# A change to a kernel

A Trainium2 kernel in Tile for eight cores. Each change is traced through the code before it is run; then its result is given, and at the end why.

## The inputs

From the reference program:

~~~python
D_MODEL = 1024
BATCH = 1
SEQ = 1024
DEPTH = 1
GRID_W = 64
N_HEADS = 8
HEAD_DIM = 64
ATTN_W = N_HEADS * HEAD_DIM
NA_WIN_H = 8
NA_WIN_W = 16
SSM_W = 512
SSM_GROUP = 16
SSM_GROUPS = SSM_W // SSM_GROUP
SSM_STATE = 64
N_DIR = 2
DT_MIN = 1e-3
DT_MAX = 1e-1
LAMBDA_RE_MAX = -1e-4
N_BRANCH = 2
IN_COLS = 3 * ATTN_W + SSM_W + N_BRANCH * D_MODEL
D_FF = 2816
PLE_DIM = 256
RMS_EPS = 1e-6
kernel_name = "hybrid_natten_s5_macaron_block"
~~~

The reference program's inputs, by name, type and shape, before any split over the cores:

~~~text
x: bfloat16 [1, 1024, 1024]
p: bfloat16 [1, 1, 1024, 256]
ffn1_norm: bfloat16 [1, 1024]
ffn1_w_gate: bfloat16 [1, 1024, 2816]
ffn1_w_up: bfloat16 [1, 1024, 2816]
ffn1_w_down: bfloat16 [1, 2816, 1024]
mix_norm: bfloat16 [1, 1024]
w_in: bfloat16 [1, 1024, 4096]
na_rpb: bfloat16 [1, 8, 15, 31]
ssm_lam_re: bfloat16 [1, 2, 32, 64]
ssm_lam_im: bfloat16 [1, 2, 32, 64]
ssm_log_dt: bfloat16 [1, 2, 32]
ssm_b_re: bfloat16 [1, 2, 32, 64, 16]
ssm_b_im: bfloat16 [1, 2, 32, 64, 16]
ssm_c_re: bfloat16 [1, 2, 32, 16, 64]
ssm_c_im: bfloat16 [1, 2, 32, 16, 64]
ssm_d: bfloat16 [1, 512]
ssm_glu_w: bfloat16 [1, 512, 512]
ssm_glu_b: bfloat16 [1, 512]
w_attn_out: bfloat16 [1, 512, 1024]
w_ssm_out: bfloat16 [1, 512, 1024]
w_out: bfloat16 [1, 1024, 1024]
ffn2_norm: bfloat16 [1, 1024]
ffn2_w_gate: bfloat16 [1, 1024, 2816]
ffn2_w_up: bfloat16 [1, 1024, 2816]
ffn2_w_down: bfloat16 [1, 2816, 1024]
ple_norm: bfloat16 [1, 1024]
ple_w_gate: bfloat16 [1, 1024, 1024]
ple_w_proj: bfloat16 [1, 256, 1024]
final_norm: bfloat16 [1024]
~~~

## The kernel

This version passes the check below. Parts that the changes do not touch are left out, as marked.

~~~python
import math
import numpy as np
from concourse import bass, mybir
from concourse.libnrt import (
    PhysicalAddress,
    get_dma_mask_from_physical,
    logical_to_physical_core_id,
)
BF = mybir.dt.bfloat16
FH = mybir.dt.float16
F32 = mybir.dt.float32
AF = mybir.ActivationFunctionType
ALU = mybir.AluOpType
AX = mybir.AxisListType
ALL8 = ("core_a", "core_b", "hbm")
PAIR = ("core_a", "core_b")
GROUPS = [list(range(8))]
NODE = 128
D = 1024
FT = 11
EPS = 1e-6
TWO_PI = 2.0 * math.pi
MAGIC = 12582912.0
def input_shard_spec():
    s = {
        "x": (None, PAIR, None),
# ... lines 27 to 31 left out
    for f in ("ffn1", "ffn2"):
        s[f + "_w_gate"] = (None, None, "hbm")
        s[f + "_w_up"] = (None, None, "hbm")
        s[f + "_w_down"] = (None, "hbm", None)
    for n in ("lam_re", "lam_im"):
        s["ssm_" + n] = (None, None, ALL8, None)
    for n in ("b_re", "b_im", "c_re", "c_im"):
        s["ssm_" + n] = (None, None, ALL8, None, None)
    return s
def _mask_table():
    t = np.full((64, 15, 64), -1e30, np.float32)
    for c in range(64):
        st = min(max(c - 8, 0), 48)
        t[c, :, st:st + 16] = 0.0
    return np.ascontiguousarray(t[::-1]).reshape(64, 960)
class K:
    def __init__(self, tc, ins, outs):
        self.tc, self.nc, self.ins, self.out = tc, tc.nc, ins, outs[0]
    def pair_send(self, dst, src):
        tc = self.tc
        with tc.collective(replica_groups=GROUPS, shared_outs=[dst], sems=1, alternate_barrier_sems=True) as cc:
            for arm in tc.SwitchCoreId([mybir.EngineType.Pool], n=NODE):
                ps = arm.pa.phys
                peer = PhysicalAddress.from_phys(ps ^ 1)
                cc.remote_dma(
                    dst, src, remote_sem=cc.sems[0], pid=peer.pnc, routing_id=peer.rid,
                    dma_engine_mask=get_dma_mask_from_physical(ps, ps ^ 1),
                )
            cc.wait_inc(cc.sems[0], 16, acquire=[dst])
    def root_gather(self, every, mine):
        tc = self.tc
        with tc.collective(replica_groups=GROUPS, shared_outs=[every[:]], sems=1,
                           alternate_barrier_sems=True) as cc:
            for arm in tc.SwitchCoreId([mybir.EngineType.Pool], n=NODE):
# ... lines 66 to 71 left out
                if r == 0:
                    inc = sum(get_dma_mask_from_physical(p, phys[0]).bit_count() for p in phys)
                    cc.wait_inc(cc.sems[0], inc, acquire=[every[:]])
    def rstd(self, h, name):
        nc = self.nc
        junk = self.work.tile([128, D], BF, name="junk", tag="junk")
        ss = self.small.tile([128, 1], F32, name=f"ss_{name}")
        nc.scalar.activation(junk[:], h, AF.Square, accum_out=ss[:])
        ms = self.small.tile([128, 1], F32, name=f"ms_{name}")
        nc.gpsimd.tensor_scalar(ms[:], ss[:], 1.0 / D, EPS, ALU.mult, ALU.add)
        r = self.small.tile([128, 1], F32, name=f"rstd_{name}")
        nc.gpsimd.tensor_tensor(r[:], ms[:], self.mhalf[:], ALU.pow)
        return r
    def transpose8(self, dst3, src, gain=None):
        nc = self.nc
        dt = src.dtype
        tp = self.ps_t.tile([128, 8, 128], dt, name="tp", tag="tp")
        for k in range(8):
            nc.tensor.transpose(tp[:, k, :], src[:, k * 128:(k + 1) * 128],
                                (self.ident if dt == BF else self.identh)[:])
        for q in range(2):
            sl = slice(q * 4, q * 4 + 4)
            if gain is None:
                if q == 0:
                    nc.vector.tensor_copy(dst3[:, sl, :], tp[:, sl, :])
                else:
                    nc.scalar.copy(dst3[:, sl, :], tp[:, sl, :])
            else:
                nc.vector.tensor_tensor(
                    dst3[:, sl, :], tp[:, sl, :],
                    gain[:, sl].unsqueeze(2).to_broadcast([128, 4, 128]), ALU.mult)
    def norm_T(self, h, gain, dst3, name):
        nc = self.nc
        r = self.rstd(h, name)
        hs = self.work.tile([128, D], FH, name="hs", tag="hs")
        nc.vector.tensor_scalar(hs[:], h, r[:], None, ALU.mult)
        self.transpose8(dst3, hs, gain)
    CHUNKS = ((0, 2), (2, 5), (5, 8), (8, 11))
    def load_gu(self, f, chunks):
        nc = self.nc
        g = self.ins[f + "_w_gate"][0].rearrange("(k p) c -> p k c", p=128)
        u = self.ins[f + "_w_up"][0].rearrange("(k p) c -> p k c", p=128)
        gu = {}
        for a, b in chunks:
            n, off = (b - a) * 128, 4096 * a
            for j, src in ((0, g), (1, u)):
                t = self.arA.tile([128, 8, n], BF, name=f"{f}_{j}_{a}", offset=off + 16 * n * j)
                nc.sync.dma_start(out=t[:], in_=src[:, :, a * 128:b * 128])
                for i in range(a, b):
                    gu[j, i] = t[:, :, (i - a) * 128:(i - a + 1) * 128]
        return gu
    def load_down(self, f):
        nc = self.nc
        d = self.ins[f + "_w_down"][0].rearrange("(k p) c -> p k c", p=128)
        wd = self.arB.tile([128, FT, D], BF, name=f"{f}_d", offset=0)
        for a, b in ((0, 6), (6, 11)):
            nc.sync.dma_start(out=wd[:, a:b, :], in_=d[:, a:b, :])
        return wd
    def ffn(self, w, xT, recv):
        nc = self.nc
        gu, wd = w
        hT = self.work.tile([128, FT, 2, 128], BF, name="hT", tag="hT")
        for f in range(FT):
            ps = self.ps_a.tile([128, 2, 256], F32, name="gu", tag="a")
# ... lines 136 to 139 left out
            sil = self.work.tile([128, 256], F32, name="sil", tag="sil", bufs=2)
# ... lines 141 to 143 left out
        send = self.work.tile([128, D], BF, name="send", tag="send")
        for side in (1, 0):
            ps = self.ps_b.tile([128, D], F32, name="dn", tag="b")
# ... lines 147 to 156 left out
    def finish_ffn(self, ps, recv, res, name):
        nc = self.nc
        xr = self.work.tile([128, D], F32, name="xr", tag="xr")
        nc.vector.scalar_tensor_tensor(xr[:], recv[:], 0.5, res, ALU.mult, ALU.add)
        h = self.keep.tile([128, D], F32, name=name, tag="h", bufs=2)
        for n in range(2):
            ns = slice(n * 512, n * 512 + 512)
            nc.vector.scalar_tensor_tensor(h[:, ns], ps[:, ns], 0.5, xr[:, ns], ALU.mult, ALU.add)
        return h
    def ssm_load(self):
        ins, sp, eng = self.ins, self.ssm, self.nc.sync
        lamraw = sp.tile([8, 2, 64], BF, name="lamraw")
        for j, n in ((0, "ssm_lam_re"), (1, "ssm_lam_im")):
            eng.dma_start(out=lamraw[:, j, :], in_=ins[n][0].rearrange("d g p -> (d g) p"))
        ldt = sp.tile([128, 8], BF, name="ldt")
        eng.dma_start(out=ldt[:], in_=ins["ssm_log_dt"][0].rearrange("d g -> (d g)").partition_broadcast(128))
        craw = sp.tile([128, 2, 64], BF, name="craw")
        for j, n in ((0, "ssm_c_re"), (1, "ssm_c_im")):
            eng.dma_start(out=craw[:, j, :], in_=ins[n][0].rearrange("d g o p -> (d g o) p"))
        bnat = self.work.tile([8, 2, 1024], BF, name="bnat", tag="xr")
        for j, n in ((0, "ssm_b_re"), (1, "ssm_b_im")):
            eng.dma_start(out=bnat[:, j, :], in_=ins[n][0].rearrange("d g p i -> (d g) (p i)"))
        dn = sp.tile([4, 16], BF, name="dn")
        eng.dma_start(out=dn[:], in_=ins["ssm_d"][0].rearrange("(g i) -> g i", i=16))
        self.ssm_raw = (lamraw, ldt, craw, bnat, dn)
    def ssm_prepare(self):
        nc, ins, keep = self.nc, self.ins, self.keep
        sp = self.ssm
        V, G = nc.vector, nc.gpsimd
        lamraw, ldt, craw, bnat, dn = self.ssm_raw
        idb = self.ident
        f2 = lambda t: t.rearrange("p a b -> p (a b)")
        tl = self.ps_t.tile([128, 8, 128], BF, name="tpl", tag="tp")
# ... lines 190 to 193 left out
        lam = sp.tile([128, 2, 8], F32, name="lam")
        V.tensor_copy(lam[:], tl[:, 0:2, 0:8])
        dt_ = self.ps_t.tile([128, 8, 128], BF, name="tpd", tag="tp")
        d8 = sp.tile([4, 8, 16], BF, name="d8")
        V.tensor_copy(d8[:], dn[:].unsqueeze(1).to_broadcast([4, 8, 16]))
        nc.tensor.transpose(dt_[:, 0, 0:4], f2(d8[:]), idb[0:4, 0:4])
        dcol = sp.tile([128, 4], F32, name="dcol")
        V.tensor_copy(dcol[:], dt_[:, 0, 0:4])
        tb = self.ps_t.tile([128, 16, 8], BF, name="tpb", tag="tp")
        bv = bnat[:].rearrange("r j (p i) -> r i j p", i=16)
        for i in range(16):
            for j in range(2):
                nc.tensor.transpose(tb[j * 64:j * 64 + 64, i, :], bv[:, i, j, :], idb[0:8, 0:8])
        Y1 = sp.tile([128, 8, 16], F32, name="Y1")
        V.tensor_copy(Y1[:], tb[:].rearrange("p i d -> p d i"))
        Y1b = sp.tile([128, 8, 16], BF, name="Y1b")
        V.tensor_copy(Y1b[:], tb[:].rearrange("p i d -> p d i"))
        tcx = self.ps_t.tile([128, 8, 128], BF, name="tpc", tag="tp")
        nc.tensor.transpose(tcx[:, 0, :], f2(craw[:]), idb[:])
        cT = sp.tile([128, 128], BF, name="cT")
        V.tensor_copy(cT[:], tcx[:, 0, :])
        swap = sp.tile([128, 2, 64], BF, name="swapm")
        V.tensor_copy(swap[:, 0, :], idb[:, 64:128])
        V.tensor_copy(swap[:, 1, :], idb[:, 0:64])
        sw = self.ps_b.tile([128, 2, 128], F32, name="sw", tag="b")
        nc.tensor.matmul(sw[:, 0, :], lhsT=f2(swap[:]), rhs=cT[:], start=True, stop=True)
        nc.tensor.matmul(sw[:, 1, :], lhsT=f2(swap[:]), rhs=f2(Y1b[:]), start=True, stop=True)
        X1 = sp.tile([128, 8, 16], F32, name="X1")
        X2 = sp.tile([128, 8, 16], F32, name="X2")
        Y2 = sp.tile([128, 8, 16], F32, name="Y2")
# ... lines 224 to 227 left out
        def T(shape=(128, 8), dt=F32):
            n_[0] += 1
            return sp.tile(list(shape), dt, name=f"sp{n_[0]}")
# ... lines 231 to 255 left out
        rc = T()
# ... lines 257 to 260 left out
        E = T((128, 2, 9, 8))
        P = T((128, 2, 9, 8))
# ... lines 263 to 269 left out
        for q in range(2):
            V.tensor_tensor(P[:, q, 1, :], E[:, q, 1, :], mag[:], ALU.mult)
        def cmul(dst_re, dst_im, ar, ai, br, bi, shape):
            t1, t2, t3, t4 = T(shape), T(shape), T(shape), T(shape)
            V.tensor_tensor(t1[:], ar, br, ALU.mult)
            V.tensor_tensor(t2[:], ai, bi, ALU.mult)
            V.tensor_tensor(dst_re, t1[:], t2[:], ALU.subtract)
            V.tensor_tensor(t3[:], ar, bi, ALU.mult)
            V.tensor_tensor(t4[:], ai, br, ALU.mult)
            V.tensor_tensor(dst_im, t3[:], t4[:], ALU.add)
# ... lines 280 to 298 left out
        b16 = lambda t: t.unsqueeze(2).to_broadcast([128, 8, 16])
        def lin(a, ca, b, cb, op):
            o, t1, t2 = T((128, 8, 16)), T((128, 8, 16)), T((128, 8, 16))
            V.tensor_tensor(t1[:], a[:], b16(ca[:]), ALU.mult)
            V.tensor_tensor(t2[:], b[:], b16(cb[:]), ALU.mult)
            V.tensor_tensor(o[:], t1[:], t2[:], op)
            return o
        BB1 = lin(Y1, cr, Y2, ci, ALU.add)
        BB2 = lin(Y2, cr, Y1, ci, ALU.subtract)
        big = lambda nm, dt=F32: sp.tile([128, 8, 9, 16], dt, name=nm)
        CL1, CL2, VB = big("CL1", BF), big("CL2", BF), sp.tile([128, 8, 8, 16], BF, name="VB")
        CLr = sp.tile([128, 4, 8, 16], BF, name="CLr")
        Pk = lambda q, d: P[:, q].rearrange("p k d -> p d k")[:, d * 4:d * 4 + 4, :]
        w1 = sp.tile([128, 4, 9, 16], F32, name="w1", tag="u1")
        w2 = sp.tile([128, 4, 9, 16], F32, name="w2", tag="u2")
# ... lines 314 to 331 left out
        CM1 = keep.tile([128, 8, 8, 16], BF, name="CM1")
        CM2 = keep.tile([128, 8, 8, 16], BF, name="CM2")
# ... lines 334 to 337 left out
        Z = sp.tile([128, 8, 240], BF, name="Z")
        V.memset(Z[:], 0.0)
        V.tensor_copy(Z[:, :, 112:128], BB1[:])
        TZ = keep.tile([128, 4, 128], BF, name="TZ")
        tz = self.ps_a.tile([128, 4, 128], F32, name="tz", tag="a")
        for g in range(4):
            for s in range(8):
                nc.tensor.matmul(tz[:, g, s * 16:128], lhsT=Z[:, g, 112 - 16 * s:240 - 16 * s],
                                 rhs=CL1[:, g, 0:8 - s, :], start=s == 0, stop=False)
            for s in range(8):
                nc.tensor.matmul(tz[:, g, 0:(s + 1) * 16], lhsT=Z[:, 4 + g, 112 - 16 * s:240 - 16 * s],
                                 rhs=CLr[:, g, 7 - s:8, :], start=False, stop=s == 7)
        for g in range(4):
            V.scalar_tensor_tensor(TZ[:, g, :], self.ident[:], dcol[:, g:g + 1], tz[:, g, :],
                                   ALU.mult, ALU.add)
        VM = keep.tile([128, 8, 128], BF, name="VM")
        VMS = keep.tile([128, 8, 128], BF, name="VMS")
        tv = self.ps_t.tile([128, 8, 128], BF, name="tpv", tag="tp")
        for k in range(8):
            nc.tensor.transpose(tv[:, k, :], VB[:, k].rearrange("p a b -> p (a b)"), self.ident[:])
        nc.scalar.copy(VM[:], tv[:])
        V.tensor_copy(VMS[:, :, 0:64], tv[:, :, 64:128])
        V.tensor_scalar(VMS[:, :, 64:128], tv[:, :, 0:64], -1.0, None, ALU.mult)
        CS = sp.tile([128, 2, 8, 128], F32, name="CS")
        V.memset(CS[:, 0, :, 0:1], 1.0)
# ... lines 363 to 367 left out
        u1 = sp.tile([128, 2, 8, 64], F32, name="u1", tag="u1")
        u2 = sp.tile([128, 2, 8, 64], F32, name="u2", tag="u2")
# ... lines 370 to 385 left out
        A8 = keep.tile([128, 8, 128], F32, name="A8")
        G.tensor_copy(A8[:], mag8[:].unsqueeze(2).to_broadcast([128, 8, 128]))
        G.memset(A8[:, :, 0:1], 0.0)
        CSb = keep.tile([128, 2, 8, 128], BF, name="CSb")
        G.tensor_copy(CSb[:], CS[:])
        self.ssm_m = (CM1, CM2, TZ, VM, VMS, CSb, A8)
    def run(self):
        tc, nc, ins = self.tc, self.nc, self.ins
        from contextlib import ExitStack
        with ExitStack() as st:
            pool = lambda name, bufs=1, **kw: st.enter_context(tc.tile_pool(name=name, bufs=bufs, **kw))
# ... lines 397 to 401 left out
            PS = bass.MemoryType.PSUM
            self.ps_a = ps_a = pool("psa", 2, space=PS)
            self.ps_b = ps_b = pool("psb", 2, space=PS)
            self.ps_t = ps_t = pool("pst", 2, space=PS)
            ssm_pool = tc.tile_pool(name="ssm", bufs=1)
            self.ssm = ssm_pool.__enter__()
            pid = nc.partition_id()
            own = (pid % 2) * 128
            xo = keep.tile([128, 2, D], BF, name="xo", tag="xo")
            nc.sync.dma_start(out=xo[:, 0, :], in_=ins["x"][0][bass.ds(own, 128), :])
            nc.sync.dma_start(out=xo[:, 1, :], in_=ins["x"][0][bass.ds(128 - own, 128), :])
            id_np = np.eye(128, dtype=np.float32)
            idd = nc.inline_tensor(id_np, name="c_ident")
            self.ident = keep.tile([128, 128], BF, name="ident")
            nc.gpsimd.dma_start(out=self.ident[:], in_=idd[:])
            self.identh = keep.tile([128, 128], FH, name="identh")
            nc.vector.tensor_copy(self.identh[:], self.ident[:])
            flipd = nc.inline_tensor(np.ascontiguousarray(np.eye(64, dtype=np.float32)[::-1]), name="c_flip")
            flip = keep.tile([64, 64], BF, name="flip")
            nc.gpsimd.dma_start(out=flip[:], in_=flipd[:])
            self.mhalf = small.tile([128, 1], F32, name="mhalf")
            nc.vector.memset(self.mhalf[:], -0.5)
            self.sgn_pm = small.tile([128, 1], F32, name="sgn_pm")
            nc.vector.memset(self.sgn_pm[0:64], 1.0)
            nc.vector.memset(self.sgn_pm[64:128], -1.0)
            self.sgn_mp = small.tile([128, 1], F32, name="sgn_mp")
            nc.vector.memset(self.sgn_mp[0:64], -1.0)
            nc.vector.memset(self.sgn_mp[64:128], 1.0)
            graw = work.tile([36, 128], BF, name="graw", tag="pt")
# ... lines 431 to 434 left out
            tg_ = ps_t.tile([128, 36], BF, name="tgain", tag="tp")
            nc.tensor.transpose(tg_[:], graw[:], self.ident[0:36, 0:36])
            gains = keep.tile([128, 36], F32, name="gains")
            nc.vector.tensor_copy(gains[:], tg_[:])
            g1, gm, g2, gp = (gains[:, 8 * i:8 * i + 8] for i in range(4))
            hglub = keep.tile([128, 4], F32, name="hglub")
            nc.vector.tensor_scalar(hglub[:], gains[:, 32:36], 0.5, None, ALU.mult)
            gu1 = self.load_gu("ffn1", self.CHUNKS[:1])
            self.ssm_load()
            gu1 |= self.load_gu("ffn1", self.CHUNKS[1:])
            w1 = gu1, self.load_down("ffn1")
            T64 = keep.tile([64, 15, 64], BF, name="T64", tag="T64")
            maskd = nc.inline_tensor(_mask_table(), name="c_mask")
            mask = work.tile([64, 960], BF, name="mask", tag="hT")
            nc.gpsimd.dma_start(out=mask[:], in_=maskd[:])
            padd = nc.dram_tensor("rpbpad", [15, 160], BF)
            zrow = self.ssm.tile([15, 160], BF, name="zrow")
            nc.vector.memset(zrow[:], 0.0)
            nc.gpsimd.dma_start(out=zrow[:, 64:95], in_=ins["na_rpb"][0][0])
            nc.gpsimd.dma_start(out=padd[:], in_=zrow[:])
            braw = work.tile([64, 15, 64], BF, name="biasraw", tag="send")
            src = bass.AP(padd, 16, [[1, 64], [160, 15], [1, 64]])
            nc.gpsimd.dma_start(out=braw[:], in_=src)
            nc.vector.tensor_tensor(T64[:].rearrange("p a b -> p (a b)"),
                                    braw[:].rearrange("p a b -> p (a b)"), mask[:], ALU.add)
            xT = work.tile([128, 2, 8, 128], FH, name="xT", tag="xT")
            for s in range(2):
                self.norm_T(xo[:, s, :], g1, xT[:, s], f"x{s}")
            with tc.high_priority(offset=-400):
                self.ssm_prepare()
            ssm_pool.__exit__(None, None, None)
            late = st.enter_context(tc.tile_pool(name="late", bufs=1, reuse_waits="tile"))
            recv1 = keep.tile([128, D], BF, name="recv1", tag="recv")
            ps = self.ffn(w1, xT, recv1)
            wq = wpool.tile([128, 8, 4, 64], BF, name="wq")
# ... lines 470 to 472 left out
            wgt = wpool.tile([128, 8, 2048], BF, name="wgt", tag="wgt")
# ... lines 474 to 476 left out
            def load_k(name, kt, cols, tag):
                t = late.tile([128, kt, cols], BF, name=name, tag=tag)
                nc.sync.dma_start(out=t[:], in_=ins[name][0].rearrange("(k p) c -> p k c", p=128))
                return t
# ... lines 481 to 485 left out
            uT = work.tile([128, 8, 128], FH, name="uT", tag="uT")
            self.norm_T(h1[:], gm, uT, "m")
            uall = arB.tile([128, 8, 8, 128], FH, name="uall", offset=0)
            with tc.collective(replica_groups=GROUPS, shared_outs=[uall[:]], sems=1) as cc:
                n = cc.remote_dma_broadcast_einops(
                    uall[:].rearrange("p r k t -> p r (k t)"), uT[:].rearrange("p k t -> p (k t)"),
                    remote_sem=cc.sems[0], repeat="R p f -> S p R f")
                cc.wait_inc(cc.sems[0], n, acquire=[uall[:]])
            gu2 = self.load_gu("ffn2", self.CHUNKS[:2])
            tg = work.tile([128, 2048], BF, name="tg", tag="xT")
            for n in range(4):
                ps = ps_a.tile([128, 512], F32, name="gps", tag="a")
# ... lines 498 to 501 left out
            qv = arB.tile([128, 1024], FH, name="qv", offset=16384)
            qT, vT = qv, qv
            kT = arB.tile([64, 1024], FH, name="kT", offset=18432)
            sP = arB.tile([64, 8, 128], BF, name="sP", offset=20480)
            for n in range(2):
                ns = slice(n * 512, n * 512 + 512)
                for j in range(2):
                    ps = ps_a.tile([128, 512], F32, name="qps", tag="a")
# ... lines 510 to 513 left out
                    if j == 0:
                        nc.scalar.mul(qT[0:64, ns], ps[0:64, :], 0.125)
                        nc.vector.tensor_copy(kT[:, ns], ps[64:128, :])
                    else:
                        nc.vector.tensor_copy(sP[:, :, n * 64:(n + 1) * 64],
                                              ps[0:64, :].rearrange("p (c t) -> p t c", t=8))
                        nc.scalar.copy(vT[64:128, ns], ps[64:128, :])
            U = keep.tile([128, 4, 128], BF, name="U")
            sd = nc.dram_tensor("s_scratch", [64, 1024], BF)
# ... lines 523 to 526 left out
            va = keep.tile([128, 8, 64], FH, name="va")
            vo = keep.tile([128, 7, 64], FH, name="vo")
            tv = ps_t.tile([128, 16, 64], FH, name="tpv2", tag="tp")
            for j in range(8):
                nc.tensor.transpose(tv[:, j, :], vT[64:128, j * 128:(j + 1) * 128],
                                    self.identh[64:128, 64:128])
            for j in range(7):
                nc.tensor.transpose(tv[:, 8 + j, :], vT[64:128, 64 + j * 128:192 + j * 128],
                                    self.identh[64:128, 64:128])
            nc.vector.tensor_copy(va[:], tv[:, 0:8, :])
            nc.vector.tensor_copy(vo[:], tv[:, 8:15, :])
            att = late.tile([128, 8, 64], BF, name="att")
            idb = self.ident
            for b in range(8):
                S = ps_a.tile([128, 512], F32, name="S", tag="a")
                rows = []
                for hf in range(2):
                    r = 2 * b + hf
                    rs = min(max(r - 4, 0), 8)
                    rows.append(rs)
                    hp = slice(hf * 64, hf * 64 + 64)
                    nc.tensor.matmul(S[hp, :], lhsT=qT[0:64, r * 64:(r + 1) * 64],
                                     rhs=kT[:, rs * 64:rs * 64 + 512], start=True, stop=False)
                    nc.tensor.matmul(S[hp, :], lhsT=flip[:],
                                     rhs=T64[:].rearrange("p a b -> p (a b)")[:, (7 + rs - r) * 64:(15 + rs - r) * 64],
                                     start=False, stop=True)
                mx = small.tile([128, 1], F32, name="mx", bufs=2)
                nc.vector.tensor_reduce(mx[:], S[:], AX.X, ALU.max, negate=True)
                P = arA.tile([128, 512], FH, name=f"P{b}", offset=32768 + 1024 * (b % 2))
                sm = small.tile([128, 1], F32, name="sm", bufs=2)
                nc.scalar.activation(P[:], S[:], AF.Exp, bias=mx[:], accum_out=sm[:])
                rc = small.tile([128, 1], F32, name="rc", bufs=2)
                nc.vector.reciprocal(rc[:], sm[:])
                tp = ps_t.tile([128, 4, 128], FH, name="tpP", tag="tp")
                for j in range(4):
                    nc.tensor.transpose(tp[:, j, :], P[:, j * 128:(j + 1) * 128], self.identh[:])
                PT = arA.tile([128, 4, 128], FH, name=f"PT{b}", offset=34816 + 1024 * (b % 2))
                if b % 2:
                    nc.scalar.copy(PT[:], tp[:])
                else:
                    nc.vector.tensor_copy(PT[:], tp[:])
                O = ps_b.tile([128, 64], F32, name="O", tag="b")
                for hf in range(2):
                    rs = rows[hf]
                    hp = slice(hf * 64, hf * 64 + 64)
                    for j in range(4):
                        vv = va[:, rs // 2 + j, :] if rs % 2 == 0 else vo[:, rs // 2 + j, :]
                        nc.tensor.matmul(O[hp, :], lhsT=PT[:, j, hp], rhs=vv, start=j == 0, stop=j == 3)
                nc.vector.tensor_scalar(att[:, b, :], O[:], rc[:], None, ALU.mult)
            attr = late.tile([128, 8, 64], BF, name="attr")
            with tc.collective(replica_groups=GROUPS, shared_outs=[attr[:]], sems=1) as cc:
                n = cc.remote_dma_broadcast_einops(attr[:], att[:], remote_sem=cc.sems[0],
                                                   rearrange="R P S F -> S P R F")
                cc.wait_inc(cc.sems[0], n, acquire=[attr[:]])
            CM1, CM2, TZ, VM, VMS, CS, A8 = self.ssm_m
            Ur = keep.tile([128, 4, 128], BF, name="Ur")
            nc.gpsimd.tensor_copy(Ur[:], U[:, :, ::-1])
            V1 = ps_b.tile([128, 8, 128], F32, name="V1", tag="b")
            V2 = ps_b.tile([128, 8, 128], F32, name="V2", tag="b")
            for W, VV in ((VM, V1), (VMS, V2)):
                for dg in range(8):
                    nc.tensor.matmul(VV[:, dg, :], lhsT=W[:, dg, :],
                                     rhs=(U if dg < 4 else Ur)[:, dg % 4, :], start=True, stop=True)
            va1 = arA.tile([128, 8, 128], F32, name="va1", offset=20480)
            va2 = arA.tile([128, 8, 128], F32, name="va2", offset=24576)
            nc.vector.tensor_tensor(va1[:], V1[:], CS[:, 0], ALU.mult)
            nc.vector.tensor_tensor(va2[:], V2[:], CS[:, 1], ALU.mult)
            nc.vector.tensor_tensor(va1[:], va1[:], va2[:], ALU.add)
            zz = arA.tile([128, 8, 128], F32, name="zz", offset=28672)
            fl = lambda t: t.rearrange("p a b -> p (a b)")
            nc.vector.tensor_tensor_scan(fl(zz[:]), fl(A8[:]), fl(va1[:]), 0.0, ALU.mult, ALU.add)
            XC = arA.tile([128, 8, 129], BF, name="XC", offset=36864)
            XS = arA.tile([128, 8, 129], BF, name="XS", offset=38944)
            for X, q in ((XC, 0), (XS, 1)):
                nc.gpsimd.memset(X[:, 0:4, 0:1], 0.0)
                nc.gpsimd.memset(X[:, 4:8, 128:129], 0.0)
                nc.vector.tensor_tensor(X[:, 0:4, 1:129], zz[:, 0:4], CS[:, q, 0:4], ALU.mult)
                nc.vector.tensor_tensor(X[:, 4:8, 0:128][:, :, ::-1], zz[:, 4:8], CS[:, q, 4:8], ALU.mult)
            Y = ps_a.tile([128, 4, 8, 16], F32, name="Y", tag="a")
            for g in range(4):
                yo = Y[:, g].rearrange("p a b -> p (a b)")
                nc.tensor.matmul(yo, lhsT=U[:, g, :], rhs=TZ[:, g, :], start=True, stop=False)
                for X, CM in ((XC, CM1), (XS, CM2)):
                    nc.tensor.matmul(yo, lhsT=X[:, g, 0:128], rhs=CM[:, g], start=False, stop=False)
                    nc.tensor.matmul(yo, lhsT=X[:, 4 + g, 1:129], rhs=CM[:, 4 + g], start=False,
                                     stop=X is XS)
            gy = late.tile([128, 8, 64], BF, name="gy")
            nc.scalar.activation(gy[:].rearrange("p t (g o) -> p g t o", g=4), Y[:], AF.Gelu_apprx_tanh)
            yr = late.tile([128, 8, 64], BF, name="yr")
            with tc.collective(replica_groups=GROUPS, shared_outs=[yr[:]], sems=1) as cc:
                n = cc.remote_dma_broadcast_einops(yr[:], gy[:], remote_sem=cc.sems[0],
                                                   rearrange="R (S c) t e -> S (c t) R e")
                cc.wait_inc(cc.sems[0], n, acquire=[yr[:]])
            gu2 |= self.load_gu("ffn2", self.CHUNKS[2:])
            w2 = gu2, self.load_down("ffn2")
            tA = ps_t.tile([128, 4, 128], BF, name="tA", tag="tp")
            for k in range(4):
                nc.tensor.transpose(tA[:, k, :], fl(attr[:])[:, k * 128:(k + 1) * 128], idb[:])
            four = work.tile([128, 4, 4, 128], BF, name="four", tag="hT")
            aT, yT, hy, y2 = (four[:, i] for i in range(4))
            nc.vector.tensor_copy(aT, tA[:])
            tY = ps_t.tile([128, 4, 128], BF, name="tY", tag="tp")
            for k in range(4):
                nc.tensor.transpose(tY[:, k, :], fl(yr[:])[:, k * 128:(k + 1) * 128], idb[:])
            nc.vector.tensor_copy(yT, tY[:])
            nc.scalar.mul(hy, tY[:], 0.5)
            zt = work.tile([128, 4, 128], F32, name="zt", tag="junk")
            gl = ps_a.tile([128, 4, 128], F32, name="gl", tag="a")
# ... lines 635 to 638 left out
            for c in range(4):
                nc.scalar.activation(zt[:, c, :], gl[:, c, :], AF.Tanh, bias=hglub[:, c:c + 1], scale=0.5)
            nc.vector.scalar_tensor_tensor(fl(y2), fl(zt[:]), 1.0, fl(hy), ALU.add, ALU.mult)
            mixed = work.tile([128, D], BF, name="mixed", tag="hs")
            ma = work.tile([128, D], F32, name="ma", tag="xr")
            pa = ps_b.tile([128, D], F32, name="pa", tag="b")
            pb = ps_b.tile([128, D], F32, name="pb", tag="b")
# ... lines 646 to 651 left out
            mb = work.tile([128, D], BF, name="mb", tag="junk")
# ... lines 653 to 658 left out
            mT = work.tile([128, 8, 128], BF, name="mT", tag="uT")
            self.transpose8(mT, mixed)
            po = ps_b.tile([128, D], F32, name="po", tag="b")
            h2 = keep.tile([128, D], F32, name="h2", tag="h", bufs=2)
# ... lines 663 to 668 left out
            x2T = work.tile([128, 2, 8, 128], FH, name="x2T", tag="xT")
            x2o = work.tile([128, 8, 128], FH, name="x2o", tag="uT")
# ... lines 671 to 674 left out
            recv2 = keep.tile([128, D], BF, name="recv2", tag="recv")
            ps = self.ffn(w2, x2T, recv2)
            wpg = wpool.tile([128, 8, 2048], BF, name="wpg", tag="wgt")
            nc.sync.dma_start(out=wpg[:, :, 0:D], in_=ins["ple_w_gate"][0].rearrange("(k p) c -> p k c", p=128))
            wpp = late.tile([128, 4, D], BF, name="wpp", tag="wao")
            nc.sync.dma_start(out=wpp[:, 0:2, :], in_=ins["ple_w_proj"][0].rearrange("(k p) c -> p k c", p=128))
            pt = work.tile([128, 256], BF, name="pt", tag="pt")
            nc.gpsimd.dma_start(out=pt[:], in_=ins["p"][0][0])
            fng = keep.tile([128, D], BF, name="fng", tag="T64")
            nc.gpsimd.dma_start(out=fng[:], in_=ins["final_norm"][:].partition_broadcast(128))
            h3 = self.finish_ffn(ps, recv2, h2[:], "h3")
            tpp = ps_t.tile([128, 2, 128], BF, name="tpp", tag="tp")
            for k in range(2):
                nc.tensor.transpose(tpp[:, k, :], pt[:, k * 128:(k + 1) * 128], idb[:])
            pT = work.tile([128, 2, 128], BF, name="pT")
            nc.scalar.copy(pT[:], tpp[:])
            uP = work.tile([128, 8, 128], FH, name="uP", tag="uT")
            self.norm_T(h3[:], gp, uP, "ple")
            pp = ps_b.tile([128, D], F32, name="pproj", tag="b")
            pg = ps_b.tile([128, D], F32, name="pgate", tag="b")
            sg = keep.tile([128, D], F32, name="sg", tag="xo")
            h4 = keep.tile([128, D], F32, name="h4", tag="h", bufs=2)
            for n in range(2):
                ns = slice(n * 512, n * 512 + 512)
                for k in range(2):
                    nc.tensor.matmul(pp[:, ns], lhsT=pT[:, k, :], rhs=wpp[:, k, ns], start=k == 0, stop=k == 1)
# ... lines 701 to 708 left out
            of = work.tile([128, D], BF, name="of", tag="hs")
            nc.vector.scalar_tensor_tensor(of[:], h4[:], r[:], fng[:], ALU.mult, ALU.mult)
            every = arA.tile([128, 8, D], BF, name="every", offset=0)
            self.root_gather(every, of)
            o = self.out[0].rearrange("(r p) f -> p r f", r=8)
            with tc.If(pid == 0):
                nc.sync.dma_start(out=o[:, 0:4], in_=every[:, 0:4])
                nc.scalar.dma_start(out=o[:, 4:8], in_=every[:, 4:8])
def kernel(tc, ins, outs):
    K(tc, ins, outs).run()
~~~

## The check

Each version is built for the chip and then run in the instruction-level simulator with its race detector on. The run must end, and the outputs must be finite and agree with the reference within bounds. A version can fail by a data race, a semaphore race, a deadlock, NaN or inf, wrong values, a read of memory that it has not written, or a refusal by the build. The simulator fills memory that was never written with NaN and refuses most reads of bytes that still belong to an earlier tile. Tile gives a tile its slot at its first write; tiles of one tag take their slots in the order in which the code first writes them, while other ready work may be reordered; a deadlock over slots is found when the kernel is built. The race detector takes semaphore waits and drains, with what follows from them, as order. Queue order serves between TensorE's matmuls and transposes, except in the row-tile case below; on another engine it does not order a compute instruction's write after an earlier compute instruction's read, whatever the distance. It also counts as data races, when nothing orders them, two engines on one PSUM bank and 32-partition quadrant, reads included; two matmuls from different row tiles of one tiling mode into one bank and quadrant; and two Pool instructions in which different Q7 cores both read or both write the same 16 partitions, the cores being counted from each operand's start partition. A wait on an engine's compute instruction covers its earlier compute instructions. Most reads of SBUF or PSUM bytes last written under another tensor's name are refused, padding included.

## Change 1, to the kernel above

~~~diff
--- before.py
+++ after.py
@@ -38,12 +38,16 @@
     for n in ("b_re", "b_im", "c_re", "c_im"):
         s["ssm_" + n] = (None, None, ALL8, None, None)
     return s
-def _mask_table():
-    t = np.full((64, 15, 64), -1e30, np.float32)
-    for c in range(64):
-        st = min(max(c - 8, 0), 48)
-        t[c, :, st:st + 16] = 0.0
-    return np.ascontiguousarray(t[::-1]).reshape(64, 960)
+def _constants():
+    t = np.zeros((128, 384), np.float32)
+    t[:, 0:128] = np.eye(128)
+    for p in range(128):
+        st = min(max(p % 64 - 8, 0), 48)
+        t[p, 128:192] = -1e30
+        t[p, 128 + st:128 + st + 16] = 0.0
+    for j in range(31):
+        t[j, 192 + 78 - j] = t[j, 192 + 142 - j] = 1.0
+    return t
 class K:
     def __init__(self, tc, ins, outs):
         self.tc, self.nc, self.ins, self.out = tc, tc.nc, ins, outs[0]
@@ -88,7 +92,7 @@
         tp = self.ps_t.tile([128, 8, 128], dt, name="tp", tag="tp")
         for k in range(8):
             nc.tensor.transpose(tp[:, k, :], src[:, k * 128:(k + 1) * 128],
-                                (self.ident if dt == BF else self.identh)[:])
+                                self.ident if dt == BF else self.identh[:])
         for q in range(2):
             sl = slice(q * 4, q * 4 + 4)
             if gain is None:
@@ -209,7 +213,7 @@
         Y1b = sp.tile([128, 8, 16], BF, name="Y1b")
         V.tensor_copy(Y1b[:], tb[:].rearrange("p i d -> p d i"))
         tcx = self.ps_t.tile([128, 8, 128], BF, name="tpc", tag="tp")
-        nc.tensor.transpose(tcx[:, 0, :], f2(craw[:]), idb[:])
+        nc.tensor.transpose(tcx[:, 0, :], f2(craw[:]), idb)
         cT = sp.tile([128, 128], BF, name="cT")
         V.tensor_copy(cT[:], tcx[:, 0, :])
         swap = sp.tile([128, 2, 64], BF, name="swapm")
@@ -348,13 +352,13 @@
                 nc.tensor.matmul(tz[:, g, 0:(s + 1) * 16], lhsT=Z[:, 4 + g, 112 - 16 * s:240 - 16 * s],
                                  rhs=CLr[:, g, 7 - s:8, :], start=False, stop=s == 7)
         for g in range(4):
-            V.scalar_tensor_tensor(TZ[:, g, :], self.ident[:], dcol[:, g:g + 1], tz[:, g, :],
+            V.scalar_tensor_tensor(TZ[:, g, :], self.ident, dcol[:, g:g + 1], tz[:, g, :],
                                    ALU.mult, ALU.add)
         VM = keep.tile([128, 8, 128], BF, name="VM")
         VMS = keep.tile([128, 8, 128], BF, name="VMS")
         tv = self.ps_t.tile([128, 8, 128], BF, name="tpv", tag="tp")
         for k in range(8):
-            nc.tensor.transpose(tv[:, k, :], VB[:, k].rearrange("p a b -> p (a b)"), self.ident[:])
+            nc.tensor.transpose(tv[:, k, :], VB[:, k].rearrange("p a b -> p (a b)"), self.ident)
         nc.scalar.copy(VM[:], tv[:])
         V.tensor_copy(VMS[:, :, 0:64], tv[:, :, 64:128])
         V.tensor_scalar(VMS[:, :, 64:128], tv[:, :, 0:64], -1.0, None, ALU.mult)
@@ -410,15 +414,11 @@
             xo = keep.tile([128, 2, D], BF, name="xo", tag="xo")
             nc.sync.dma_start(out=xo[:, 0, :], in_=ins["x"][0][bass.ds(own, 128), :])
             nc.sync.dma_start(out=xo[:, 1, :], in_=ins["x"][0][bass.ds(128 - own, 128), :])
-            id_np = np.eye(128, dtype=np.float32)
-            idd = nc.inline_tensor(id_np, name="c_ident")
-            self.ident = keep.tile([128, 128], BF, name="ident")
-            nc.gpsimd.dma_start(out=self.ident[:], in_=idd[:])
+            cons = keep.tile([128, 384], BF, name="cons")
+            nc.gpsimd.dma_start(out=cons[:], in_=nc.inline_tensor(_constants(), name="c_all")[:])
+            self.ident = cons[:, 0:128]
             self.identh = keep.tile([128, 128], FH, name="identh")
-            nc.vector.tensor_copy(self.identh[:], self.ident[:])
-            flipd = nc.inline_tensor(np.ascontiguousarray(np.eye(64, dtype=np.float32)[::-1]), name="c_flip")
-            flip = keep.tile([64, 64], BF, name="flip")
-            nc.gpsimd.dma_start(out=flip[:], in_=flipd[:])
+            nc.vector.tensor_copy(self.identh[:], self.ident)
             self.mhalf = small.tile([128, 1], F32, name="mhalf")
             nc.vector.memset(self.mhalf[:], -0.5)
             self.sgn_pm = small.tile([128, 1], F32, name="sgn_pm")
@@ -443,20 +443,28 @@
             self.ssm_load()
             gu1 |= self.load_gu("ffn1", self.CHUNKS[1:])
             w1 = gu1, self.load_down("ffn1")
-            T64 = keep.tile([64, 15, 64], BF, name="T64", tag="T64")
-            maskd = nc.inline_tensor(_mask_table(), name="c_mask")
-            mask = work.tile([64, 960], BF, name="mask", tag="hT")
-            nc.gpsimd.dma_start(out=mask[:], in_=maskd[:])
-            padd = nc.dram_tensor("rpbpad", [15, 160], BF)
-            zrow = self.ssm.tile([15, 160], BF, name="zrow")
-            nc.vector.memset(zrow[:], 0.0)
-            nc.gpsimd.dma_start(out=zrow[:, 64:95], in_=ins["na_rpb"][0][0])
-            nc.gpsimd.dma_start(out=padd[:], in_=zrow[:])
-            braw = work.tile([64, 15, 64], BF, name="biasraw", tag="send")
-            src = bass.AP(padd, 16, [[1, 64], [160, 15], [1, 64]])
-            nc.gpsimd.dma_start(out=braw[:], in_=src)
-            nc.vector.tensor_tensor(T64[:].rearrange("p a b -> p (a b)"),
-                                    braw[:].rearrange("p a b -> p (a b)"), mask[:], ALU.add)
+            rpb = work.tile([15, 31], BF, name="rpb", tag="pt")
+            nc.gpsimd.dma_start(out=rpb[:], in_=ins["na_rpb"][0][0])
+            with tc.high_priority(offset=-200):
+                tr = ps_t.tile([31, 16], BF, name="trpb", tag="tp")
+                nc.tensor.transpose(tr[:, 0:15], rpb[:], self.ident[0:15, 0:15])
+                rpbT = work.tile([31, 15], BF, name="rpbT", tag="rpbT")
+                nc.vector.tensor_copy(rpbT[:], tr[:, 0:15])
+                tb = ps_b.tile([128, 64, 16], F32, name="tbias", tag="b")
+                for kc in range(64):
+                    sel = cons[0:31, 192 + 63 - kc:192 + 191 - kc]
+                    nc.tensor.matmul(tb[:, kc, 0:15], lhsT=sel,
+                                     rhs=rpbT[:], start=True, stop=True)
+                TE = keep.tile([128, 16, 64], BF, name="TE", tag="TE")
+                BT = keep.tile([128, 9, 64], BF, name="BT")
+                for hp, d0 in ((slice(0, 64), 0), (slice(64, 128), 1)):
+                    mk = cons[hp, 128:192].unsqueeze(1).to_broadcast([64, 15, 64])
+                    nc.vector.tensor_tensor(TE[hp, d0:d0 + 15, :],
+                                            tb[hp, :, 0:15].rearrange("p k d -> p d k"), mk, ALU.add)
+                nc.vector.memset(BT[0:64, 8, :], -1e30)
+                nc.vector.memset(BT[64:128, 0, :], -1e30)
+                nc.gpsimd.tensor_copy(BT[0:64, 0:8, :], TE[0:64, 3:11, :])
+                nc.gpsimd.tensor_copy(BT[64:128, 1:9, :], TE[64:128, 4:12, :])
             xT = work.tile([128, 2, 8, 128], FH, name="xT", tag="xT")
             for s in range(2):
                 self.norm_T(xo[:, s, :], g1, xT[:, s], f"x{s}")
@@ -524,60 +532,7 @@
             sdv = sd[:].rearrange("(g i) (t c) -> t i g c", i=16, t=8)
             for t in range(8):
                 (nc.sync, nc.scalar)[t % 2].dma_start(out=U[t * 16:(t + 1) * 16], in_=sdv[t])
-            va = keep.tile([128, 8, 64], FH, name="va")
-            vo = keep.tile([128, 7, 64], FH, name="vo")
-            tv = ps_t.tile([128, 16, 64], FH, name="tpv2", tag="tp")
-            for j in range(8):
-                nc.tensor.transpose(tv[:, j, :], vT[64:128, j * 128:(j + 1) * 128],
-                                    self.identh[64:128, 64:128])
-            for j in range(7):
-                nc.tensor.transpose(tv[:, 8 + j, :], vT[64:128, 64 + j * 128:192 + j * 128],
-                                    self.identh[64:128, 64:128])
-            nc.vector.tensor_copy(va[:], tv[:, 0:8, :])
-            nc.vector.tensor_copy(vo[:], tv[:, 8:15, :])
-            att = late.tile([128, 8, 64], BF, name="att")
-            idb = self.ident
-            for b in range(8):
-                S = ps_a.tile([128, 512], F32, name="S", tag="a")
-                rows = []
-                for hf in range(2):
-                    r = 2 * b + hf
-                    rs = min(max(r - 4, 0), 8)
-                    rows.append(rs)
-                    hp = slice(hf * 64, hf * 64 + 64)
-                    nc.tensor.matmul(S[hp, :], lhsT=qT[0:64, r * 64:(r + 1) * 64],
-                                     rhs=kT[:, rs * 64:rs * 64 + 512], start=True, stop=False)
-                    nc.tensor.matmul(S[hp, :], lhsT=flip[:],
-                                     rhs=T64[:].rearrange("p a b -> p (a b)")[:, (7 + rs - r) * 64:(15 + rs - r) * 64],
-                                     start=False, stop=True)
-                mx = small.tile([128, 1], F32, name="mx", bufs=2)
-                nc.vector.tensor_reduce(mx[:], S[:], AX.X, ALU.max, negate=True)
-                P = arA.tile([128, 512], FH, name=f"P{b}", offset=32768 + 1024 * (b % 2))
-                sm = small.tile([128, 1], F32, name="sm", bufs=2)
-                nc.scalar.activation(P[:], S[:], AF.Exp, bias=mx[:], accum_out=sm[:])
-                rc = small.tile([128, 1], F32, name="rc", bufs=2)
-                nc.vector.reciprocal(rc[:], sm[:])
-                tp = ps_t.tile([128, 4, 128], FH, name="tpP", tag="tp")
-                for j in range(4):
-                    nc.tensor.transpose(tp[:, j, :], P[:, j * 128:(j + 1) * 128], self.identh[:])
-                PT = arA.tile([128, 4, 128], FH, name=f"PT{b}", offset=34816 + 1024 * (b % 2))
-                if b % 2:
-                    nc.scalar.copy(PT[:], tp[:])
-                else:
-                    nc.vector.tensor_copy(PT[:], tp[:])
-                O = ps_b.tile([128, 64], F32, name="O", tag="b")
-                for hf in range(2):
-                    rs = rows[hf]
-                    hp = slice(hf * 64, hf * 64 + 64)
-                    for j in range(4):
-                        vv = va[:, rs // 2 + j, :] if rs % 2 == 0 else vo[:, rs // 2 + j, :]
-                        nc.tensor.matmul(O[hp, :], lhsT=PT[:, j, hp], rhs=vv, start=j == 0, stop=j == 3)
-                nc.vector.tensor_scalar(att[:, b, :], O[:], rc[:], None, ALU.mult)
-            attr = late.tile([128, 8, 64], BF, name="attr")
-            with tc.collective(replica_groups=GROUPS, shared_outs=[attr[:]], sems=1) as cc:
-                n = cc.remote_dma_broadcast_einops(attr[:], att[:], remote_sem=cc.sems[0],
-                                                   rearrange="R P S F -> S P R F")
-                cc.wait_inc(cc.sems[0], n, acquire=[attr[:]])
+            fl = lambda t: t.rearrange("p a b -> p (a b)")
             CM1, CM2, TZ, VM, VMS, CS, A8 = self.ssm_m
             Ur = keep.tile([128, 4, 128], BF, name="Ur")
             nc.gpsimd.tensor_copy(Ur[:], U[:, :, ::-1])
@@ -593,10 +548,9 @@
             nc.vector.tensor_tensor(va2[:], V2[:], CS[:, 1], ALU.mult)
             nc.vector.tensor_tensor(va1[:], va1[:], va2[:], ALU.add)
             zz = arA.tile([128, 8, 128], F32, name="zz", offset=28672)
-            fl = lambda t: t.rearrange("p a b -> p (a b)")
             nc.vector.tensor_tensor_scan(fl(zz[:]), fl(A8[:]), fl(va1[:]), 0.0, ALU.mult, ALU.add)
-            XC = arA.tile([128, 8, 129], BF, name="XC", offset=36864)
-            XS = arA.tile([128, 8, 129], BF, name="XS", offset=38944)
+            XC = arA.tile([128, 8, 129], BF, name="XC", offset=37888)
+            XS = arA.tile([128, 8, 129], BF, name="XS", offset=39968)
             for X, q in ((XC, 0), (XS, 1)):
                 nc.gpsimd.memset(X[:, 0:4, 0:1], 0.0)
                 nc.gpsimd.memset(X[:, 4:8, 128:129], 0.0)
@@ -610,6 +564,56 @@
                     nc.tensor.matmul(yo, lhsT=X[:, g, 0:128], rhs=CM[:, g], start=False, stop=False)
                     nc.tensor.matmul(yo, lhsT=X[:, 4 + g, 1:129], rhs=CM[:, 4 + g], start=False,
                                      stop=X is XS)
+            va = keep.tile([128, 8, 64], FH, name="va")
+            tv = ps_t.tile([128, 8, 64], FH, name="tpv2", tag="tp")
+            for j in range(8):
+                nc.tensor.transpose(tv[:, j, :], vT[64:128, j * 128:(j + 1) * 128],
+                                    self.identh[64:128, 64:128])
+            nc.vector.tensor_copy(va[:], tv[:])
+            att = late.tile([128, 8, 64], BF, name="att")
+            idb = self.ident
+            fl = lambda t: t.rearrange("p a b -> p (a b)")
+            for b in range(8):
+                inner = 2 <= b <= 5
+                rs = min(max(2 * b - 4, 0), 8)
+                nk = 576 if inner else 512
+                dr0 = 7 + rs - 2 * b
+                bias = fl(BT[:]) if inner else fl(TE[:])[:, dr0 * 64:dr0 * 64 + 512]
+                S = ps_b.tile([128, D], F32, name="S", tag="b")
+                for lo, hi in ((0, 512), (512, nk)):
+                    if lo < hi:
+                        nc.tensor.matmul(S[:, lo:hi], lhsT=qT[0:64, b * 128:(b + 1) * 128],
+                                         rhs=kT[:, rs * 64 + lo:rs * 64 + hi], start=True, stop=False)
+                        nc.tensor.matmul(S[:, lo:hi], lhsT=idb, rhs=bias[:, lo:hi], start=False, stop=True)
+                mx = small.tile([128, 1], F32, name="mx", bufs=2)
+                nc.vector.tensor_reduce(mx[:], S[:, 0:nk], AX.X, ALU.max, negate=True)
+                P = arA.tile([128, 576], FH, name=f"P{b}", offset=32768 + 1152 * (b % 2))
+                sm = small.tile([128, 1], F32, name="sm", bufs=2)
+                nc.scalar.activation(P[:, 0:nk], S[:, 0:nk], AF.Exp, bias=mx[:], accum_out=sm[:])
+                rc = small.tile([128, 1], F32, name="rc", bufs=2)
+                nc.vector.reciprocal(rc[:], sm[:])
+                tp = ps_t.tile([128, 5, 128], FH, name="tpP", tag="tp")
+                for j in range(4):
+                    nc.tensor.transpose(tp[:, j, :], P[:, j * 128:(j + 1) * 128], self.identh[:])
+                PT = arA.tile([128, 5, 128], FH, name=f"PT{b}", offset=35328 + 1280 * (b % 2))
+                if inner:
+                    nc.tensor.transpose(tp[0:64, 4, :], P[:, 512:576], self.identh[:])
+                    nc.vector.tensor_copy(PT[0:64, 4, :], tp[0:64, 4, :])
+                nc.vector.tensor_copy(PT[:, 0:2, :], tp[:, 0:2, :])
+                nc.scalar.copy(PT[:, 2:4, :], tp[:, 2:4, :])
+                O = ps_a.tile([128, 64], F32, name="O", tag="a")
+                for j in range(4):
+                    nc.tensor.matmul(O[:], lhsT=PT[:, j, :], rhs=va[:, rs // 2 + j, :], start=j == 0,
+                                     stop=j == 3 and not inner)
+                if inner:
+                    nc.tensor.matmul(O[:], lhsT=PT[0:64, 4, :], rhs=va[0:64, rs // 2 + 4, :],
+                                     start=False, stop=True)
+                nc.vector.tensor_scalar(att[:, b, :], O[:], rc[:], None, ALU.mult)
+            attr = late.tile([128, 8, 64], BF, name="attr")
+            with tc.collective(replica_groups=GROUPS, shared_outs=[attr[:]], sems=1) as cc:
+                n = cc.remote_dma_broadcast_einops(attr[:], att[:], remote_sem=cc.sems[0],
+                                                   rearrange="R P S F -> S P R F")
+                cc.wait_inc(cc.sems[0], n, acquire=[attr[:]])
             gy = late.tile([128, 8, 64], BF, name="gy")
             nc.scalar.activation(gy[:].rearrange("p t (g o) -> p g t o", g=4), Y[:], AF.Gelu_apprx_tanh)
             yr = late.tile([128, 8, 64], BF, name="yr")
@@ -621,13 +625,13 @@
             w2 = gu2, self.load_down("ffn2")
             tA = ps_t.tile([128, 4, 128], BF, name="tA", tag="tp")
             for k in range(4):
-                nc.tensor.transpose(tA[:, k, :], fl(attr[:])[:, k * 128:(k + 1) * 128], idb[:])
+                nc.tensor.transpose(tA[:, k, :], fl(attr[:])[:, k * 128:(k + 1) * 128], idb)
             four = work.tile([128, 4, 4, 128], BF, name="four", tag="hT")
             aT, yT, hy, y2 = (four[:, i] for i in range(4))
             nc.vector.tensor_copy(aT, tA[:])
             tY = ps_t.tile([128, 4, 128], BF, name="tY", tag="tp")
             for k in range(4):
-                nc.tensor.transpose(tY[:, k, :], fl(yr[:])[:, k * 128:(k + 1) * 128], idb[:])
+                nc.tensor.transpose(tY[:, k, :], fl(yr[:])[:, k * 128:(k + 1) * 128], idb)
             nc.vector.tensor_copy(yT, tY[:])
             nc.scalar.mul(hy, tY[:], 0.5)
             zt = work.tile([128, 4, 128], F32, name="zt", tag="junk")
@@ -680,12 +684,12 @@
             nc.sync.dma_start(out=wpp[:, 0:2, :], in_=ins["ple_w_proj"][0].rearrange("(k p) c -> p k c", p=128))
             pt = work.tile([128, 256], BF, name="pt", tag="pt")
             nc.gpsimd.dma_start(out=pt[:], in_=ins["p"][0][0])
-            fng = keep.tile([128, D], BF, name="fng", tag="T64")
+            fng = keep.tile([128, D], BF, name="fng", tag="TE")
             nc.gpsimd.dma_start(out=fng[:], in_=ins["final_norm"][:].partition_broadcast(128))
             h3 = self.finish_ffn(ps, recv2, h2[:], "h3")
             tpp = ps_t.tile([128, 2, 128], BF, name="tpp", tag="tp")
             for k in range(2):
-                nc.tensor.transpose(tpp[:, k, :], pt[:, k * 128:(k + 1) * 128], idb[:])
+                nc.tensor.transpose(tpp[:, k, :], pt[:, k * 128:(k + 1) * 128], idb)
             pT = work.tile([128, 2, 128], BF, name="pT")
             nc.scalar.copy(pT[:], tpp[:])
             uP = work.tile([128, 8, 128], FH, name="uP", tag="uT")
~~~

### Trace

1. The diff in order.
   - `_constants()` builds one [128, 384] table: identity, column mask, selector.
   - `self.ident` becomes the AP `cons[:, 0:128]`, and its `[:]` uses are dropped.
   - The separate ident, flip, mask, DRAM `padd`, `zrow`, `braw` and `T64` go.
   - New are `rpb` (tag pt), `tr` (ps_t), `rpbT`, `tb` (ps_b, two banks), `TE`, `BT`, 64 selector matmuls, five Vector writes and two Pool copies.
   - SSM work moves ahead of attention, and XC/XS move to 37888/39968.
   - Attention now handles two rows at a time: S in ps_b, O in ps_a, `vo` gone, inner blocks of 576 keys.
   - `fng` takes tag TE.

2. Do the selector columns stay in bounds and pick the right bias? For kc=0 the slice is 255:383, for kc=31 it is 224:352, for kc=63 it is 192:320, all inside 384. `sel[j, m]` is 1 where 63-kc+m equals 78-j or 142-j. For m<64 the first gives j=15+kc-m; for m>=64 the second gives j=15+kc-(m-64). The removed code had j=p+kc-48 with p=63-c, hence 15+kc-c, which is equal. The stray ones need a column distance of at least 49, where the mask is -1e30. This closes.

3. Are `tr` and `tb` written soundly? The transpose of [15, 31] gives 15 bf16 columns. The Trainium skill's PSUM page warns that an odd count zeroes the following half-word; that is column 15 of the 16-wide tile and is not read. Each kc writes 15 floats at byte 64*kc of `tb`, so 32 matmuls fit per bank and none straddles. Every one has `start=True`; a clear removes bits and not data, and nothing accumulates across them. Column 15 is excluded by `tb[hp, :, 0:15]`.

4. Is every TE and BT cell that is read also written? The lower half fills TE rows 0..14, the upper half rows 1..15. Outer blocks have dr0 = 7, 5, 3, 1 for b = 0, 1, 6, 7, so rows 7..14, 5..12, 3..10, 1..8: all written in both halves. For inner b, rs=2b-4. The lower query needs relative row 3+k for k=0..7, which is `TE[0:64, 3:11, :]`. The upper needs 2+k for k=1..8, stored one higher, which is `4:12`. The memsets fill row 8 below and row 0 above. BT is complete and the values match the old windows.

5. Attention bounds: b=0 reads kT 0:512; b=2 reads 0:576; b=5 has rs=6 and reads 384:960; b=7 reads 512:1024. S uses columns 0:512 in its first bank and 512:576 in the second, each with its own start. `va[0:64, rs // 2 + 4]` reaches index 7 at b=5. PT slot 4 is written and read on partitions 0:64 only, and only for inner blocks. P, `tp` and S are read only over what was written.

6. Does the arena overlap? P ends at 32768+2*1152=35072, PT runs 35328..37888, XC 37888..39952, XS 39968..42032, and the weight chunks reach 45056. No live pair collides. SBUF growth is 640 bytes in keep (cons +768, BT +1152, minus 256, 128 and 896), with a small `rpbT` and a smaller ssm pool; the total cannot be formed.

7. Can Y starve O in ps_a? Y is held until `gy`, written after the loop in the code. O can cycle through the other slot. Even if O1 took Y's slot, `gy` depends only on Y, so no cycle forms. V1 and V2 release ps_b before S needs both slots. `rpb` follows `graw` in tag pt and needs only the gains transpose to finish. No deadlock appears.

8. PSUM sharing: Vector and Scalar both read `tp` in one bank; Tile serializes two engines on a same-bank pair within one tile. The QK matmul has 64 rows and the identity matmul 128, so they are not two row tiles of one mode. That closes too.

9. New Pool instructions:
   `nc.gpsimd.tensor_copy(BT[0:64, 0:8, :], TE[0:64, 3:11, :])`
   `nc.gpsimd.tensor_copy(BT[64:128, 1:9, :], TE[64:128, 4:12, :])`
   Operands are SBUF and legal, and TE is written by Vector first. But the check counts cores from an operand's start partition. In the second copy core 0 takes partitions 64..79, core 1 takes 80..95, core 2 takes 96..111 and core 3 takes 112..127. The other Pool instructions printed start at partition 0, where those partitions belong to cores 4..7. Between the two copies themselves there is no clash: cores 0..3 are on 0..63, then on 64..127.

10. What orders the second copy against its Pool neighbours? Take `G.tensor_copy(CSb[:], CS[:])`, 128 partitions from 0: core 4 reads and writes 64..79, which core 0 of the BT copy also reads and writes. The bytes differ, so no overlap of their bytes creates a wait between them.
    - If CSb goes first, the BT copy waits on Vector's TE writes. Those depend on `tb` and the mask, and no printed step makes Vector wait for CSb before then; its reader is `va1`, far later.
    - If BT goes first, CSb waits for the writers of CS. BT's first reader is the bias matmul at b=2, long after.

    The A8 copy and `rstd`'s `nc.gpsimd.tensor_scalar(ms[:], ss[:], ...)` have the same shape.

11. Can an indirect wait close it? Vector's `hs` waits on Pool's `rstd`, so an x `rstd` issued before BT may be covered when `hs` precedes the TE writes. By its data, an x `rstd` issued after BT waits only on Scalar's `ss`, which does not follow from BT, so its data would not order that pair. The collectives in `ffn` might insert a drain, but those lines are partly left out. Pool queue order does not help: the Trainium skill's GPSIMD page says consecutive Pool instructions are not a barrier between Q7 cores. The hidden ssm lines could add a link, but none printed does. This suspicion stays open and is the finding.

12. Weighing: values, bounds, slots, banks and the written cells of TE and BT all close. The remaining fault is the Pool copy started at partition 64, whose cores 0..3 share partitions 64..127 with cores 4..7 of neighbouring full-height Pool work, with no printed wait in either order. The forecast is a data race reported on the Pool engine; residual doubt rests on unseen waits.

Verdict before the run: it fails with a data race (chance of passing: 27 in 100).

### Result

The version passed the check.

## Why change 1 passed

A near version was refused by the build:

~~~text
AssertionError: matmul: the stationary operand (lhsT) lowers to [[320, 31], [0, 2], [1, 64]], which must be a [K, M] pattern with exactly one free dimension (got 3 dims including the partition dim); slice or rearrange lhsT so its free dims merge (the compiler back end: "RHS AP can only have one free dimension")
~~~

From that version to this one:

~~~diff
--- before.py
+++ after.py
@@ -40,5 +40,5 @@
     return s
 def _constants():
-    t = np.zeros((128, 320), np.float32)
+    t = np.zeros((128, 384), np.float32)
     t[:, 0:128] = np.eye(128)
     for p in range(128):
@@ -47,5 +47,5 @@
         t[p, 128 + st:128 + st + 16] = 0.0
     for j in range(31):
-        t[j, 192 + 78 - j] = 1.0
+        t[j, 192 + 78 - j] = t[j, 192 + 142 - j] = 1.0
     return t
 class K:
@@ -415,5 +415,5 @@
             nc.sync.dma_start(out=xo[:, 0, :], in_=ins["x"][0][bass.ds(own, 128), :])
             nc.sync.dma_start(out=xo[:, 1, :], in_=ins["x"][0][bass.ds(128 - own, 128), :])
-            cons = keep.tile([128, 320], BF, name="cons")
+            cons = keep.tile([128, 384], BF, name="cons")
             nc.gpsimd.dma_start(out=cons[:], in_=nc.inline_tensor(_constants(), name="c_all")[:])
             self.ident = cons[:, 0:128]
@@ -453,6 +453,6 @@
                 tb = ps_b.tile([128, 64, 16], F32, name="tbias", tag="b")
                 for kc in range(64):
-                    sel = cons[0:31, 192 + 63 - kc:192 + 127 - kc]
-                    nc.tensor.matmul(tb[:, kc, 0:15], lhsT=sel.unsqueeze(1).to_broadcast([31, 2, 64]),
+                    sel = cons[0:31, 192 + 63 - kc:192 + 191 - kc]
+                    nc.tensor.matmul(tb[:, kc, 0:15], lhsT=sel,
                                      rhs=rpbT[:], start=True, stop=True)
                 TE = keep.tile([128, 16, 64], BF, name="TE", tag="TE")
~~~

The riskiest new access is `nc.tensor.matmul(tb[:, kc, 0:15], lhsT=sel, ...)`, whose output needs the same 64 columns in both partition halves. The near version repeated them with `sel.unsqueeze(1).to_broadcast([31, 2, 64])`. The message prints that operand as `[[320, 31], [0, 2], [1, 64]]`: a zero step followed by a unit step cannot merge, and the builder's rule, stated in the message, is a [K, M] pattern with exactly one free dimension for lhsT.

This version puts the repetition in the data. `t[j, 192 + 78 - j] = t[j, 192 + 142 - j] = 1.0` places a second one 64 columns on, and `sel = cons[0:31, 192 + 63 - kc:192 + 191 - kc]` is a plain run of 128 columns. The widening to 384 goes with it: at kc=0 the slice is 255:383, beyond the old 320.

Each wide slice can also catch the other half's one, at j = 79+kc-m for m below 64 and j = kc-49-c for upper column c. With j in 0..30 both need a column distance of at least 49. There the mask adds -1e30, so the values hold.

On a chip. No chip run of this version is shown, and a pass in the simulator leaves that open.

The trace in hindsight. Step 2 checked the bounds and values of `sel` but never asked whether `lhsT=sel` is a legal stationary pattern. `sel` has one partition dimension and one unit-step run of 128, which would have closed that risk.

The wrong verdict came from steps 9 to 12. The core count for `nc.gpsimd.tensor_copy(BT[64:128, 1:9, :], TE[64:128, 4:12, :])` is right, and the hazard is real. The forecast took the lack of a printed wait as a likely lack of any wait, though steps 11 and 12 left unseen waits open. `tc.high_priority(offset=-200)` and `tc.high_priority(offset=-400)` mean that the issue order cannot be read off the text, and step 11 itself found an ordered case: Pool's `rstd`, then Vector's `hs`, the TE writes, and the copy. The race was only a suspicion, yet it was ranked as the forecast. The detector reported no race in the schedule built; which waits order the copy against A8 and CSb is not shown, and other schedules are not run.

To carry over. When a change feeds matmul a sliced or broadcast lhsT, write out its lowered pattern and check that the free dimensions merge into one. When a broadcast is replaced by a wider table, recheck slice bounds and stray entries.
